# A change to a kernel

A Trainium2 kernel in Tile. Each change is traced through the code before it is run; then its result is given, and at the end why.

## The inputs

From the reference program:

~~~python
D_MODEL = 1024
BATCH = 1
SEQ = 256
DEPTH = 2
HEAD_DIM = 64
Q_BLOCK = 128
NSA_HEADS = 8
NSA_KV_HEADS = 2
CMP_LEN = 32
CMP_STRIDE = 16
CMP_HIDDEN = 256
SLC_LEN = 64
SLC_TOPN = 16
NSA_WINDOW = 512
FORCE_SCORE = 1e4
SB_HEADS = 4
SWA_HEADS = 4
SWA_KV_HEADS = 2
SWA_WINDOW = 128
NUM_BUCKETS = 32
MAX_DISTANCE = 128
N_BIAS_HEADS = NSA_HEADS + SWA_HEADS
D_FF = 2816
NORM_EPS = 1e-6
NEG_INF = -1e30
N_BRANCHES = 3
SPLIT_SIZES = (
    NSA_HEADS * HEAD_DIM,
    NSA_KV_HEADS * HEAD_DIM, NSA_KV_HEADS * HEAD_DIM,
    NSA_KV_HEADS * HEAD_DIM, NSA_KV_HEADS * HEAD_DIM,
    NSA_KV_HEADS * HEAD_DIM, NSA_KV_HEADS * HEAD_DIM,
    3 * NSA_HEADS,
    SB_HEADS * HEAD_DIM, SB_HEADS * HEAD_DIM, SB_HEADS * HEAD_DIM,
    SWA_HEADS * HEAD_DIM, SWA_KV_HEADS * HEAD_DIM, SWA_KV_HEADS * HEAD_DIM,
    N_BRANCHES * D_MODEL,
)
D_IN = sum(SPLIT_SIZES)
SPLIT_POINTS = tuple(int(p) for p in np.cumsum(SPLIT_SIZES)[:-1])
GRID_W = 64
CTX_LEN = 256
EPS = 1e-6
def setup_inputs(seed=0):
    out = dict(first_inputs(seed))
    for name, value in second_inputs(seed + 1).items():
        if name != "x":
            out[name + "_2"] = value
    return out
def setup_inputs(seed=0):
    import zlib
    import numpy as np
    out = dict(_drawn_inputs(seed))
    spreads = {}
    factors = {'ffn1_norm': 3.906,
     'mix_norm': 3.49,
     'nsa_q_norm': 8.0,
     'nsa_k_norm': 8.0,
     'swa_q_norm': 8.0,
     'swa_k_norm': 8.0,
     'swa_sinks': 62.592,
     'ffn2_norm': 4.733,
     'norm_mix_g_2': 4.305,
     'norm_mlp_g_2': 25.041,
     'hy_conv_b_2': 4.547,
     'attn_sink_2': 8.0,
     'final_g_2': 20.576,
     'ret_log_rate_2': 27.712,
     'od_w_in_2': 8.0,
     'od_w_out_2': 8.0}
    for name, (base, spread) in spreads.items():
        noise = np.random.default_rng([zlib.crc32(name.encode()), seed]).standard_normal(out[name].shape)
        drawn = base * np.exp(spread * noise) if base else spread * noise
        out[name] = jnp.asarray(drawn.astype(out[name].dtype))
    for name, factor in factors.items():
        out[name] = (out[name] * factor).astype(out[name].dtype)
    return out
~~~

## The kernel

This version passes the check below. Parts that the changes do not touch are left out, as marked.

~~~python
import math
from contextlib import ExitStack
import numpy as np
import concourse.bacc as bacc
import concourse.bass as bass
import concourse.tile as tile
from concourse import mybir
from concourse.bass_utils import run_bass_kernel_spmd
F32 = mybir.dt.float32
F32R = mybir.dt.float32r
AF = mybir.ActivationFunctionType
ALU = mybir.AluOpType
AX = mybir.AxisListType
PS = bass.MemoryType.PSUM
DRAM = bass.MemoryType.DRAM
D = 1024
S = 256
F1 = 2816
F2 = 4096
# ... lines 20 to 25 stand in the diff
    c["ident"] = np.eye(128, dtype=np.float32)
    i = np.arange(384)
    dist = 255 - i
    d = np.maximum(dist, 0)
    df = np.maximum(d, 1).astype(np.float32)
    large = 16 + (np.log(df / np.float32(16)) / np.float32(math.log(8.0)) * np.float32(16)).astype(np.int32)
    bucket = np.where(d < 16, d, np.minimum(large, 31))
    c["onehot"] = (np.arange(32)[:, None] == bucket[None, :]).astype(np.float32)
    rm = np.zeros((12, 384), np.float32)
# ... lines 35 to 39 left out
    c["pick"] = ((p[:, None] // 32 % 2 == np.arange(64)[None, :] // 32)
                 & (p[:, None] % 32 == np.arange(64)[None, :] % 32)).astype(np.float32)
    c["rowvalid"] = (p[:, None] >= 31).astype(np.float32)
# ... lines 43 to 62 left out
    th = 2 * np.pi * t[:, None] * (np.arange(256)[None, :] + 0.5) / 512
    cs = np.stack([np.cos(th), -np.sin(th)], 0)
# ... lines 65 to 72 left out
class Net:
    def __init__(self, ctx, nc, tc, a):
# ... lines 75 to 77 left out
        self.wp = pool("wp", 3)
        self.act = pool("act", 1)
        self.sm = pool("sm", 4)
        self.acc = pool("acc", 4, space=PS)
        self.tp = pool("tp", 4, space=PS)
# ... lines 83 to 93 left out
    def setup(self):
        nc, a = self.nc, self.a
        self.fill, self.every, self.ticks = [], 1, 0
        self.x = self.act.tile([128, 2, D], F32, name="x")
        xs = a["x"].rearrange("b (t p) d -> p (b t) d", p=128)
        nc.sync.dma_start(self.x[:, :, 0:512], xs[:, :, 0:512])
        self.ident = self.const.tile([128, 128], F32, name="k_ident")
        nc.scalar.dma_start(self.ident, a["c_ident"])
# ... lines 102 to 104 left out
        ps = self.tp.tile([128, 16], F32, name="tp")
        nc.tensor.transpose(ps, v0, self.ident[:16, :16])
        self.v0 = self.const.tile([128, 16], F32, name="v0T")
        nc.vector.tensor_copy(self.v0, ps)
        self.mhalf = self.const.tile([128, 32], F32, name="mhalf")
        nc.vector.memset(self.mhalf, -0.5)
        self.ones = self.const.tile([128, 128], F32, name="ones")
        nc.vector.memset(self.ones, 1.0)
    def setup_rest(self):
        nc, a = self.nc, self.a
        ld = nc.gpsimd.dma_start
        va = self.act.tile([128, 128], F32, name="junk", bufs=2)
        nc.vector.memset(va, 0.0)
        r = 0
        self.vrow = {}
# ... lines 120 to 142 left out
        ps = self.tp.tile([128, 2, 128], F32, name="tp")
        nc.tensor.transpose(ps[:, 0], va, self.ident)
        nc.tensor.transpose(ps[:, 1], vb, self.ident)
        self.va = self.const.tile([128, 128], F32, name="vaT")
# ... lines 147 to 151 left out
        self.rowvalid = self.load_const("rowvalid")
        self.pick = self.load_const("pick")
# ... lines 154 to 160 left out
    def drain_fill(self):
        while self.fill:
            self.fill.pop(0)()
    def gain(self, name, l):
        if name == "ffn1_norm":
            return self.v0[:, 8 * l:8 * l + 8]
        r = self.vrow[name] + 8 * l
        return self.va[:, r:r + 8]
    def wload(self, src, k0, nk, c0, cn):
        nc = self.nc
        shape = [128, 2, 512] if cn > 256 else [128, 4, 256]
        raw = self.wp.tile(shape, F32, name="wraw", bufs=4)
        hi = self.wp.tile(shape, F32R, name="whi")
# ... lines 174 to 183 left out
    def gemm(self, lhs, nk, src, c0, cn, nt, k_base=0, mid=None, done=None, skew=(False, False)):
        nc = self.nc
        out = [self.acc.tile([128, 512], F32, name="acc") for _ in range(nt)]
# ... lines 187 to 189 left out
        while i < len(plan):
# ... lines 191 to 195 left out
            part = []
# ... lines 197 to 216 left out
    def gemm_t(self, hT, nk, src, c0, cn, tok, skew=False):
        nc = self.nc
        nt = tok.stop - tok.start
        out = [self.acc.tile([128, 512], F32, name="acc")[:, :nt] for _ in range(cn // 128)]
# ... lines 221 to 224 left out
        while i < len(plan):
            n = group if i == 0 and skew else 1
            part = []
# ... lines 228 to 249 left out
    def rstd(self, ss, n, inv_n, out=None):
        nc = self.nc
        ms = self.sm.tile([128, 32], F32, name="ms")
        nc.vector.tensor_scalar(ms[:, :n], ss, inv_n, EPS, op0=ALU.mult, op1=ALU.add)
        r = out if out is not None else self.sm.tile([128, 32], F32, name="rs")
        nc.gpsimd.tensor_tensor(r[:, :n], ms[:, :n], self.mhalf[:, :n], op=ALU.pow)
        return r
    def row_stats(self, x, ss, h, nt=2):
# ... lines 258 to 261 left out
    def row_rstd(self, ss, nt=2):
# ... lines 263 to 268 left out
            ps = self.tp.tile([128, 2, 256], F32, name="tp")
# ... lines 270 to 283 left out
    def prep(self, x, w):
        hi = self.b1.tile([128, 8, 256], F32R, name="hT_hi")
        lo = self.b1.tile([128, 8, 256], F32R, name="hT_lo")
        ss = self.sm.tile([128, 4, 2], F32, name="ss")
# ... lines 288 to 290 left out
        def finish():
            lhs = lambda kt, t: (hi[:, kt, t * 128:t * 128 + 128], lo[:, kt, t * 128:t * 128 + 128])
            return lhs, self.row_rstd(ss)
        return half, finish
    def prep_mod(self, x, m, tok, kind, xA):
        nc = self.nc
        ss = self.sm.tile([128, 4, 2], F32, name="ss")
        def half(h):
            for kp in (2 * h, 2 * h + 1):
                ps = self.tp.tile([128, 2, 256], F32, name="tp")
                for j in range(2):
                    kt = 2 * kp + j
                    for t in range(2):
                        nc.tensor.transpose(ps[:, j, t * 128:t * 128 + 128], x[:, t, kt * 128:kt * 128 + 128], self.ident)
                    nc.scalar.activation(xA[:, kt], ps[:, j], AF.Copy, scale=m[:, tok, kind + 1, kt:kt + 1])
            self.row_stats(x, ss, h)
        def finish(hi, lo, col0):
            r = self.row_rstd(ss)
            dg = self.act.tile([128, 2, 128], F32, name="junk", bufs=2)
            ps = self.tp.tile([128, 2, 128], F32, name="tp")
            for t in range(2):
                nc.vector.tensor_scalar(dg[:, t], self.ident, r[:, t:t + 1], None, op0=ALU.mult)
                nc.tensor.matmul(ps[:, t], self.ones, dg[:, t], start=True, stop=True)
            rb = self.act.tile([128, 1, 256], F32, name="rb", bufs=2)
            nc.scalar.copy(rb[:, 0], ps.rearrange("p t k -> p (t k)"))
            cols = slice(col0, col0 + 256)
            for kp in range(4):
                ks = slice(2 * kp, 2 * kp + 2)
                nc.vector.tensor_mul(xA[:, ks], xA[:, ks], rb.to_broadcast([128, 2, 256]))
                for kt in (2 * kp, 2 * kp + 1):
                    sh = m[:, tok, kind, kt:kt + 1]
                    nc.scalar.activation(hi[:, kt, cols], xA[:, kt], AF.Identity, bias=sh)
                    nc.vector.scalar_tensor_tensor(lo[:, kt, cols], xA[:, kt], sh, hi[:, kt, cols].bitcast(F32),
                                                   op0=ALU.add, op1=ALU.subtract)
        return half, finish
    def residual(self, x, lhs, nk, src, f, nxt=None):
        nc = self.nc
        for h in range(2):
            def done(t, acc):
                xs = x[:, t, h * 512:h * 512 + 512]
                nc.vector.scalar_tensor_tensor(xs, acc, f, xs, op0=ALU.mult, op1=ALU.add)
            self.gemm(lhs, nk, src, h * 512, 512, 2, done=done, mid=(lambda: nxt[0](0)) if nxt and h == 1 else None)
        if nxt:
            nxt[0](1)
    def ffn(self, x, pre, wg, wu, wd, nxt, hook):
        nc, tc = self.nc, self.tc
        lhs, r = pre[1]()
        with tc.tile_pool(name="ffn", bufs=2) as fp:
# ... lines 339 to 341 left out
            for c0 in range(0, F1, 512):
                cn = min(512, F1 - c0)
                nb = cn // 128
                g = self.gemm(lhs, 8, wg, c0, cn, 2)
                u = self.gemm(lhs, 8, wu, c0, cn, 2)
                for t in range(2):
                    sg = fp.tile([128, 512], F32, name="sg")
                    nc.scalar.activation(sg[:, :cn], g[t][:, :cn], AF.Silu, scale=r[:, t:t + 1])
# ... lines 350 to 352 left out
                    ps = self.tp.tile([128, 4, 128], F32, name="tp")
                    for b in range(nb):
                        nc.tensor.transpose(ps[:, b], av[:, b * 128:b * 128 + 128], self.ident)
                    sl = (slice(None), slice(c0 // 128, c0 // 128 + nb), slice(t * 128, t * 128 + 128))
                    nc.scalar.copy(ahi[sl], ps[:, :nb])
# ... lines 358 to 363 left out
            self.drain_fill()
        return nxt
    def bias_strips(self):
# ... lines 367 to 369 left out
        with self.tc.tile_pool(name="bs", bufs=1) as bp:
            oh = bp.tile([32, 384], F32, name="oh")
            nc.sync.dma_start(oh, a["c_onehot"])
            rm = bp.tile([12, 384], F32, name="rm")
            nc.sync.dma_start(rm, a["c_rmask"])
            rb = bp.tile([32, 12], F32, name="rb")
            nc.sync.dma_start(rb, a["rel_bias"])
            ps = self.tp.tile([128, 512], F32, name="tp")
            nc.tensor.matmul(ps[:12, :384], rb, oh, start=True, stop=True)
            row = bp.tile([12, 384], F32, name="brow")
            nc.vector.tensor_add(row, ps[:12, :384], rm)
# ... lines 381 to 387 stand in the diff
        return t
    def head_stats(self, mp, src, n, r):
        nc = self.nc
        ss = self.sm.tile([128, 2, 8], F32, name="hs")
        for t in range(2):
            sq = self.act.tile([128, 8, 64], F32, name="junk", bufs=2)
            nc.scalar.activation(sq[:, :n], src[:, t].rearrange("p (h d) -> p h d", d=64), AF.Square)
            nc.vector.tensor_reduce(ss[:, t, :n], sq[:, :n], axis=AX.X, op=ALU.add)
        ms = self.sm.tile([128, 2, 8], F32, name="hm")
        nc.vector.tensor_scalar(ms[:, :, :n], ss[:, :, :n], 1.0 / 64, EPS, op0=ALU.mult, op1=ALU.add)
        nc.gpsimd.tensor_tensor(r, ms[:, :, :n],
                                self.mhalf[:, :2 * n].rearrange("p (t h) -> p t h", t=2), op=ALU.pow)
# ... lines 400 to 406 stand in the diff
    def normed_q(self, mp, src, n, gain, name):
        nc = self.nc
        r = self.sm.tile([128, 2, 8], F32, name="hr")
        self.head_stats(mp, src, n, r[:, :, :n])
        v = src.rearrange("p t (h d) -> p t h d", d=64)
        nc.vector.tensor_mul(v, v, r[:, :, :n, None].to_broadcast([128, 2, n, 64]))
        qT = mp.tile([128, n // 2, 256], F32, name=name, bufs=1)
        for i in range(0, n // 2, 2):
            ps = self.tp.tile([128, 2, 256], F32, name="tp")
            for j in range(2):
                for t in range(2):
                    nc.tensor.transpose(ps[:, j, t * 128:t * 128 + 128], src[:, t, (i + j) * 128:(i + j) * 128 + 128],
                                        self.ident)
            nc.scalar.activation(qT[:, i:i + 2], ps, AF.Copy, scale=gain)
        return qT
    def normed_k(self, mp, src, name):
        nc = self.nc
        r = self.sm.tile([128, 2, 8], F32, name="hr")
        self.head_stats(mp, src, 2, r[:, :, :2])
        kd = mp.tile([128, 2, 2, 2, 64], F32, name="kdup", bufs=1)
        for j in range(2):
            for t in range(2):
                nc.vector.tensor_mul(kd[:, t, :, j], src[:, t].rearrange("p (g d) -> p g d", d=64),
                                     r[:, t, :2, None].to_broadcast([128, 2, 64]))
        return kd
    def put_halves(self, dst0, dst1, ps, gain):
        nc = self.nc
        nc.scalar.activation(dst0, ps[0:64], AF.Copy, scale=gain[0:64])
        nc.vector.tensor_scalar(dst1, ps[64:128], gain[64:128], None, op0=ALU.mult)
    def mixer_consts(self):
        nc = self.nc
        self.KT = self.b1.tile([128, 2, 2, 2, 256], F32, name="KT")
        self.KS = self.b1.tile([128, 2, 2, 256], F32, name="KS")
        self.KC = self.b1.tile([128, 2, 2, 16], F32, name="KC")
        self.PC = self.b1.tile([128, 2, 4, 2, 16], F32, name="PC")
# ... lines 442 to 448 stand in the diff
        for kv in range(2):
            ps = self.tp.tile([128, 2, 2, 64], F32, name="tp")
            for g in range(2):
                for t in range(2):
                    for par in range(2):
# ... lines 454 to 512 stand in the diff
            ps = self.tp.tile([128, 2, 128], F32, name="tp")
            for t in range(2):
                nc.tensor.transpose(ps[:, t], kd[:, t, g].rearrange("p j d -> p (j d)"), self.ident)
            ps = ps.rearrange("p t k -> p (t k)")
            self.put_halves(dst(0, 64, g, 0), dst(64, 128, g, 1), ps, gain)
    def put_split(self, hi, lo, src):
        self.nc.scalar.copy(hi, src)
        self.nc.vector.tensor_sub(lo, src, hi.bitcast(F32))
    def nsa(self, mp, t, g, qT, strip, sc, vs, vw, vc, gates, yhi, ylo):
# ... lines 522 to 525 left out
        S = mp.tile([128, 4, 2, nk], F32, name="big", bufs=4)
        for pr in range(2):
            q = qT[:, 2 * g + pr, tok]
            if t == 0:
                ps = self.tp.tile([128, 2, 2, 128], F32, name="tp")
                nc.tensor.matmul(ps, q, self.KT[:, g, :, :, 0:128], start=True, stop=True)
                for b in range(2):
                    nc.vector.scalar_tensor_tensor(S[:, 2 * pr:2 * pr + 2, b], ps[:, :, b], 0.125, strip[:, 2 * pr:2 * pr + 2, 128:256],
                                                   op0=ALU.mult, op1=ALU.add)
            else:
                for hp in range(2):
                    ps = self.tp.tile([128, 2, 256], F32, name="tp")
                    nc.tensor.matmul(ps, q, self.KT[:, g, hp], start=True, stop=True)
                    hl = 2 * pr + hp
                    nc.vector.scalar_tensor_tensor(S[:, hl], ps, 0.125, strip[:, hl:hl + 1, 0:256].to_broadcast([128, 2, 256]),
                                                   op0=ALU.mult, op1=ALU.add)
        psc = self.tp.tile([128, 2, 32], F32, name="tp")
        for pr in range(2):
            nc.tensor.matmul(psc[:, pr], qT[:, 2 * g + pr, tok], self.KC[:, g].rearrange("p h n -> p (h n)"), start=True, stop=True)
        C = mp.tile([128, 4, 16], F32, name="C", bufs=2)
        nc.vector.scalar_tensor_tensor(C, psc.rearrange("p a (h n) -> p (a h) n", n=16), 0.125, sc[:, t], op0=ALU.mult, op1=ALU.add)
        mx = self.sm.tile([128, 12], F32, name="mx")
        nc.vector.tensor_reduce(mx[:, 0:4], C, axis=AX.X, op=ALU.max)
        nc.vector.tensor_reduce(mx[:, 4:12].rearrange("p (h b) -> p h b", b=2), S, axis=AX.X, op=ALU.max)
        nm = self.sm.tile([128, 12], F32, name="nm")
        nc.vector.tensor_scalar(nm, mx, -1.0, None, op0=ALU.mult)
        sm = self.sm.tile([128, 12], F32, name="sme")
        nc.vector.tensor_tensor(C, C, nm[:, 0:4, None].to_broadcast([128, 4, 16]), op=ALU.add)
        nc.scalar.activation(C, C, AF.Exp)
        nc.vector.tensor_reduce(sm[:, 0:4], C, axis=AX.X, op=ALU.add)
        for hl in range(4):
            for b in range(2):
                i = 4 + 2 * hl + b
                nc.scalar.activation(S[:, hl, b], S[:, hl, b], AF.Exp, bias=nm[:, i:i + 1], accum_out=sm[:, i:i + 1])
        w = self.sm.tile([128, 12], F32, name="wsm")
        nc.vector.reciprocal(w, sm)
        nc.vector.tensor_mul(w[:, 0:4], w[:, 0:4], gates[:, t, 0, 4 * g:4 * g + 4])
        for b in range(2):
            nc.vector.tensor_mul(w[:, 4 + b:12:2], w[:, 4 + b:12:2], gates[:, t, 1 + b, 4 * g:4 * g + 4])
# ... lines 565 to 570 left out
        PT = mp.tile([128, 2 * nb, 4, 128], F32, name="big", bufs=4)
        per = 4 // (2 * nb)
        for h0 in range(0, 4, per):
            ps = self.tp.tile([128, per, 2 * nb, 128], F32, name="tp")
            for j in range(per):
                for b in range(2):
                    for kb in range(nb):
                        nc.tensor.transpose(ps[:, j, b * nb + kb], S[:, h0 + j, b, kb * 128:kb * 128 + 128], self.ident)
            dst = PT[:, :, h0:h0 + per].rearrange("p b h t -> p h b t")
            if (h0 // per) % 2 == 0:
                nc.scalar.copy(dst, ps)
            else:
                nc.vector.tensor_copy(dst, ps)
        psc = self.tp.tile([32, 4, 128], F32, name="tp")
        for hl in range(4):
            nc.tensor.transpose(psc[:, hl], pc[:, hl].rearrange("p g n -> p (g n)"), self.ident)
        pcT = mp.tile([32, 4, 128], F32, name="pcT", bufs=1)
        nc.scalar.copy(pcT, psc)
        y = self.tp.tile([128, 2, 128], F32, name="tp")
        for e in range(2):
            o = y[64 * e:64 * e + 64]
            nc.tensor.matmul(o, vc, pcT[:, e::2], start=True, stop=False)
# ... lines 593 to 596 left out
        self.put_split(yhi[:, 2 * g:2 * g + 2, tok], ylo[:, 2 * g:2 * g + 2, tok], y)
    def stick(self, mp, skT, sv, yhi, ylo):
        nc = self.nc
        Z = mp.tile([128, 4, 384], F32, name="big", bufs=4)
        for pr in range(2):
            ps = self.tp.tile([128, 2, 256], F32, name="tp")
            nc.tensor.matmul(ps, skT[:, pr, 0:128], self.SQ[:, pr], start=True, stop=True)
            nc.scalar.activation(Z[:, 2 * pr:2 * pr + 2, 0:256], ps, AF.Copy, scale=0.125)
            ps = self.tp.tile([128, 2, 128], F32, name="tp")
# ... lines 606 to 610 left out
        E = mp.tile([128, 4, 384], F32, name="big", bufs=4)
        nc.scalar.activation(E, Z, AF.Abs)
        nc.scalar.activation(E, E, AF.Exp, scale=-1.0)
        nc.scalar.activation(E, E, AF.Ln, bias=1.0)
        nc.vector.scalar_tensor_tensor(E, Z, 0.0, E, op0=ALU.max, op1=ALU.add)
        for pr in range(2):
            h = slice(2 * pr, 2 * pr + 2)
            ps = self.tp.tile([128, 2, 256], F32, name="tp")
# ... lines 619 to 621 left out
        ps = self.tp.tile([128, 4, 128], F32, name="tp")
# ... lines 623 to 625 left out
        y = self.tp.tile([128, 2, 256], F32, name="tp")
# ... lines 627 to 632 left out
        self.put_split(yhi[:, 4:6], ylo[:, 4:6], y)
    def swa(self, mp, t, wqT, strip, wv, sink, yhi, ylo):
# ... lines 635 to 638 left out
        S = mp.tile([128, 4, nk], F32, name="big", bufs=4)
        if t == 0:
            ps = self.tp.tile([128, 4, 128], F32, name="tp")
            for pr in range(2):
                nc.tensor.matmul(ps[:, 2 * pr:2 * pr + 2], wqT[:, pr, tok], self.KS[:, pr, :, 0:128], start=True, stop=True)
            nc.vector.scalar_tensor_tensor(S, ps, 0.125, strip[:, :, 128:256], op0=ALU.mult, op1=ALU.add)
        else:
            for pr in range(2):
                ps = self.tp.tile([128, 2, 256], F32, name="tp")
                nc.tensor.matmul(ps, wqT[:, pr, tok], self.KS[:, pr], start=True, stop=True)
                nc.vector.scalar_tensor_tensor(S[:, 2 * pr:2 * pr + 2], ps, 0.125, strip[:, 2 * pr:2 * pr + 2], op0=ALU.mult, op1=ALU.add)
# ... lines 650 to 652 left out
        PT = mp.tile([128, nb, 4, 128], F32, name="big", bufs=4)
        per = 4 // nb
        for h0 in range(0, 4, per):
            ps = self.tp.tile([128, per, nb, 128], F32, name="tp")
            for j in range(per):
                for kb in range(nb):
                    nc.tensor.transpose(ps[:, j, kb], S[:, h0 + j, kb * 128:kb * 128 + 128], self.ident)
            nc.scalar.copy(PT[:, :, h0:h0 + per].rearrange("p b h t -> p h b t"), ps)
        y = self.tp.tile([128, 2, 128], F32, name="tp")
# ... lines 662 to 666 left out
        self.put_split(yhi[:, 6:8, tok], ylo[:, 6:8, tok], y)
    def softmax_sink(self, S, rows, sink):
        nc = self.nc
        mx = self.sm.tile([128, 4], F32, name="smx")
        nc.vector.tensor_reduce(mx, S, axis=AX.X, op=ALU.max)
        nc.vector.tensor_tensor(mx, mx, sink, op=ALU.max)
        nm = self.sm.tile([128, 4], F32, name="snm")
        nc.vector.tensor_scalar(nm, mx, -1.0, None, op0=ALU.mult)
        sm = self.sm.tile([128, 4], F32, name="ssm")
        for h, row in enumerate(rows):
            nc.scalar.activation(row, row, AF.Exp, bias=nm[:, h:h + 1], accum_out=sm[:, h:h + 1])
        es = self.sm.tile([128, 4], F32, name="ses")
        nc.vector.tensor_add(es, sink, nm)
        nc.scalar.activation(es, es, AF.Exp)
        nc.vector.tensor_add(sm, sm, es)
        w = self.sm.tile([128, 4], F32, name="sw")
        nc.vector.reciprocal(w, sm)
        return w
    def mixer(self, x, l, pre, nxt):
        nc, tc, a = self.nc, self.tc, self.a
        lhs, r = pre[1]()
        gain = lambda n: self.va[:, self.vrow[n] + l:self.vrow[n] + l + 1]
        w = a["w_in"][l]
        with tc.tile_pool(name="mix", bufs=1) as mp:
            sink = mp.tile([128, 4], F32, name="sink")
            nc.sync.dma_start(sink, a["swa_sinks"][l:l + 1].to_broadcast([128, 4]))
            strips = [self.strip(mp, 0), self.strip(mp, 4)]
            sc = mp.tile([128, 2, 2, 4, 16], F32, name="sc")
            nc.gpsimd.memset(sc, NEG)
            for g in range(2):
                nc.vector.tensor_copy(sc[:, g, 0, :, 0:7], strips[g][:, :, 159:256:16])
                nc.vector.tensor_copy(sc[:, g, 1, :, 0:15], strips[g][:, :, 31:256:16])
            yhi = mp.tile([128, 8, 256], F32R, name="yhi")
            ylo = mp.tile([128, 8, 256], F32R, name="ylo")
# ... lines 701 to 720 stand in the diff
                for j in range(2):
                    for t in range(2):
                        nc.tensor.transpose(ps[:, j, t * 128:t * 128 + 128], sqk[:, t, i * 256 + j * 128:i * 256 + j * 128 + 128], self.ident)
                if i == 0:
                    nc.scalar.copy(self.SQ[0:64, :, 0], ps[0:64])
                    nc.vector.tensor_copy(self.SQ[64:128, :, 1], ps[64:128])
                else:
                    nc.scalar.copy(skT, ps)
            svq = self.nat(mp, w, 1816, 512, lhs, r, "svq")
            self.stick(mp, skT, svq[:, :, 0:256], yhi, ylo)
            wqT = self.normed_q(mp, svq[:, :, 256:512], 4, gain("swa_q_norm"), "wqT")
            wkv = self.nat(mp, w, 2328, 256, lhs, r, "wkv")
            kd = self.normed_k(mp, wkv[:, :, 0:128], "kd")
            self.key_tiles(kd, lambda p0, p1, g, hp: self.KS[p0:p1, g, hp], gain("swa_k_norm"))
# ... lines 735 to 750 stand in the diff
                acc = self.gemm(lambda kt, t: (yhi[:, kt, t * 128:t * 128 + 128], ylo[:, kt, t * 128:t * 128 + 128]),
                                nk, src, h * 512, 512, 2, k_base=k0)
# ... lines 753 to 774 stand in the diff
                self.split_T(M, h, None, mhi, mlo)
            nxt = nxt()
            self.residual(x, lambda kt, t: (mhi[:, kt, t * 128:t * 128 + 128], mlo[:, kt, t * 128:t * 128 + 128]),
                          8, a["w_out"][l], 0.5, nxt)
        return nxt
    def ada_setup(self):
        nc = self.nc
        th = self.sm.tile([128, 16], F32, name="cth16", bufs=1)
        cv = self.vb[:, 71:87]
        nc.scalar.activation(th, cv, AF.Tanh, scale=0.5)
        nc.vector.tensor_scalar(th, th, 1.0, 0.5, op0=ALU.add, op1=ALU.mult)
        self.cT = self.const.tile([128, 8, 32], F32, name="cT")
        nc.vector.memset(self.cT, 0.0)
        for tok in range(2):
            nc.vector.tensor_mul(self.cT[:, :, tok], cv[:, tok * 8:tok * 8 + 8], th[:, tok * 8:tok * 8 + 8])
        self.mods = [self.dram.tile([2, 6 * D], F32, name="mods%d" % i) for i in range(2)]
    def ada(self, i, grp):
# ... lines 792 to 794 left out
        def step(kt, hf):
            if kt == 0 and hf == 0:
                st["ps"] = self.tp.tile([128, 512], F32, name="tp")
# ... lines 798 to 803 left out
            raw = self.wp.tile([128, 1024], F32, name="wraw", bufs=4)
            c0 = grp * 2048 + hf * 1024
            nc.sync.dma_start(raw, w[kt * 128:kt * 128 + 128, c0:c0 + 1024])
            for cc in range(2):
                c = 2 * hf + cc
                nc.tensor.matmul(ps[32 * c:32 * c + 32], self.cT[:, kt], raw[:, cc * 512:cc * 512 + 512],
# ... lines 810 to 817 left out
    def mod_columns(self, i):
        nc = self.nc
        raw = self.act.tile([96, 128], F32, name="modraw", bufs=1)
        nc.gpsimd.dma_start(raw, self.mods[i].rearrange("t (k d) -> (t k) d", d=128))
        ps = self.tp.tile([128, 96], F32, name="tp")
        nc.tensor.transpose(ps, raw, self.ident[:96, :96])
        m = self.const.tile([128, 2, 6, 8], F32, name="modT%d" % i)
        nc.vector.tensor_copy(m.rearrange("p t m k -> p (t m k)"), ps)
        for kind, n in ((1, "norm_mix_g_2"), (4, "norm_mlp_g_2")):
            r = self.vrow[n] + 8 * i
            for t in range(2):
                nc.vector.scalar_tensor_tensor(m[:, t, kind], m[:, t, kind], 1.0, self.va[:, r:r + 8],
                                               op0=ALU.add, op1=ALU.mult)
        return m
    def mod_row(self, pool, i, tok, kind, name):
        t = pool.tile([128, D], F32, name=name) if pool else name
        self.nc.gpsimd.dma_start(t, self.mods[i][tok:tok + 1, kind * D:kind * D + D].to_broadcast([128, D]))
        return t
    def add_gated(self, xs, acc, gate):
        nc = self.nc
        tmp = self.act.tile([128, 512], F32, name="junk", bufs=2)
        nc.vector.tensor_mul(tmp, acc, gate)
        nc.vector.tensor_add(xs, xs, tmp)
    def sine(self, pool, arg):
# ... lines 842 to 845 left out
        nc.vector.tensor_scalar(k, k, magic, None, op0=ALU.add)
        nc.vector.tensor_scalar(k, k, -magic, None, op0=ALU.add)
        c1 = 6.28125
        nc.vector.scalar_tensor_tensor(arg, k, -c1, arg, op0=ALU.mult, op1=ALU.add)
        nc.vector.scalar_tensor_tensor(arg, k, -(2 * math.pi - c1), arg, op0=ALU.mult, op1=ALU.add)
# ... lines 851 to 853 left out
    def hyena_filter(self):
# ... lines 855 to 857 left out
        with tc.tile_pool(name="hyf", bufs=1) as hp:
            zT = self.load_to(hp, eng=nc.gpsimd, src=a["c_hyz"], shape=[33, 256], name="hyz")
            tn = self.load_to(hp, eng=nc.gpsimd, src=a["c_hyt"], shape=[128, 2], name="hyt")
            w1 = self.load_to(hp, eng=nc.gpsimd, src=a["hy_w1_2"][0], shape=[33, 64], name="hyw1")
            w2 = self.load_to(hp, eng=nc.gpsimd, src=a["hy_w2_2"][0], shape=[64, 64], name="hyw2")
            w3 = self.load_to(hp, eng=nc.gpsimd, src=a["hy_w3_2"][0], shape=[64, 1024], name="hyw3")
            dec = self.load_to(hp, eng=nc.gpsimd, src=a["hy_decay_2"].rearrange("l two d -> l (two d)").to_broadcast([128, 1024]), shape=[128, 1024], name="hydec")
# ... lines 865 to 867 left out
                ps = self.tp.tile([64, 256], F32, name="tp")
# ... lines 869 to 879 left out
                    ps = self.tp.tile([128, 512], F32, name="tp")
# ... lines 881 to 884 left out
            ps = self.tp.tile([128, 4], F32, name="tp")
# ... lines 886 to 898 left out
            pr = self.tp.tile([1, 512], F32, name="tp")
# ... lines 900 to 908 left out
                    ps = self.tp.tile([128, 512], F32, name="tp")
# ... lines 910 to 913 left out
    def even(self, x, ctx, hT, m, new_hT):
# ... lines 915 to 917 left out
        lhs = lambda kt, t: (xh[:, kt, t * 128:t * 128 + 128], xl[:, kt, t * 128:t * 128 + 128])
        with tc.tile_pool(name="even", bufs=1) as ep:
            big = lambda: ep.tile([128, 4, 512], F32, name="b8", bufs=5)
            yhi = ep.tile([128, 8, 512], F32R, name="yhi")
            ylo = ep.tile([128, 8, 512], F32R, name="ylo")
# ... lines 923 to 925 left out
            kv = ep.tile([128, 4, 256], F32, name="kv")
# ... lines 927 to 948 left out
            kd = ep.tile([128, 4, 2, 2, 64], F32, name="b4", bufs=4)
# ... lines 950 to 954 left out
                ps = self.tp.tile([128, 512], F32, name="tp")
# ... lines 956 to 959 left out
            qT = big()
            for i in range(4):
                ps = self.tp.tile([128, 512], F32, name="tp")
# ... lines 963 to 965 left out
            def attend(t):
# ... lines 967 to 969 left out
                o = self.tp.tile([128, 8, 64], F32, name="tp")
                wt = self.sm.tile([128, 8], F32, name="aw")
                for i in range(4):
# ... lines 973 to 976 left out
                        ps = self.tp.tile([128, 2, 256], F32, name="tp")
# ... lines 978 to 983 left out
                            ps = self.tp.tile([128, 512], F32, name="tp")
# ... lines 985 to 993 left out
                    sm = self.sm.tile([128, 2], F32, name="asm")
# ... lines 995 to 1003 left out
                        ps = self.tp.tile([128, per, nb, 128], F32, name="tp")
# ... lines 1005 to 1020 left out
                ps = self.tp.tile([128, 4, 128], F32, name="tp")
# ... lines 1022 to 1046 left out
                ps = self.tp.tile([128, 512], F32, name="tp")
# ... lines 1048 to 1064 left out
                        ps = self.tp.tile([128, 512], F32, name="tp")
# ... lines 1066 to 1077 left out
                    ps = self.tp.tile([128, 2, 256], F32, name="tp")
# ... lines 1079 to 1098 left out
    def out_gated(self, x, ctx, lhs, nk, src, rows, pres=None, new_hT=None):
# ... lines 1100 to 1120 left out
    def mlp(self, x, ctx, hT, i, make_pres=None, new_hT=None):
        nc, tc, a = self.nc, self.tc, self.a
        w1, w2 = a["mlp_w1_2"][i], a["mlp_w2_2"][i]
# ... lines 1124 to 1127 left out
        with tc.tile_pool(name="mlp", bufs=1) as mp:
            rows = [self.mod_row(mp, i, tok, 5, "gm%d" % tok) for tok in range(2 if ctx is not None else 1)]
            for part in range(F2 // 512 // nchunk):
                parts = []
                for ch in range(nchunk):
# ... lines 1133 to 1136 left out
                    for c, acc in enumerate(accs):
                        rl = mp.tile([128, ntok], F32, name="rl", bufs=2)
                        nc.scalar.activation(rl, acc, AF.Relu)
                        sq = mp.tile([128, ntok], F32, name="sq", bufs=2)
# ... lines 1141 to 1144 left out
                lhs = lambda kt, t: tuple(p[:, kt % 4, t * 128:t * 128 + 128] for p in parts[kt // 4])
# ... lines 1146 to 1150 left out
    def odd(self, x, hT, m, new_hT):
# ... lines 1152 to 1154 left out
        lhs = lambda kt, t: (xh[:, kt, t * 128:t * 128 + 128], xl[:, kt, t * 128:t * 128 + 128])
        lat = lambda kt, t: lhs(kt, t + 2)
        with tc.tile_pool(name="odd", bufs=1) as op:
            yhi = op.tile([128, 16, 256], F32R, name="yhi")
            ylo = op.tile([128, 16, 256], F32R, name="ylo")
# ... lines 1160 to 1181 left out
            for h in range(4):
# ... lines 1183 to 1197 left out
                    st = op.tile([128, 512], F32, name="strip", bufs=2)
# ... lines 1199 to 1206 left out
                        ps = self.tp.tile([128, 2, 256], F32, name="tp")
# ... lines 1208 to 1215 left out
                for r in range(2):
                    g = self.gemm(lat, 8, w, 4096 + r * 2048 + h * 512, 512, 2)
                    sT, plan = sts[r]
                    for t in range(2):
# ... lines 1220 to 1222 left out
                        o = self.tp.tile([128, 512], F32, name="tp")
# ... lines 1224 to 1227 left out
                        ss = self.sm.tile([128, 32], F32, name="oss")
# ... lines 1229 to 1236 left out
                    ps = self.tp.tile([128, 4, 128], F32, name="tp")
# ... lines 1238 to 1248 left out
    def second(self, x, out):
        nc, tc, a = self.nc, self.tc, self.a
        m0, m1 = self.modT
        with tc.tile_pool(name="h2", bufs=1) as hp:
# ... lines 1253 to 1259 left out
            with tc.tile_pool(name="pre", bufs=1) as pp:
                for t, tok, c0 in ((ctx, 1, 0), (x, 0, 256)):
                    xA = pp.tile([128, 8, 256], F32, name="xA%d" % tok)
                    half, finish = self.prep_mod(t, m0, tok, 0, xA)
# ... lines 1264 to 1277 left out
            ss = self.sm.tile([128, 4, 2], F32, name="ss")
# ... lines 1279 to 1285 left out
def body(nc, tc, a, out, stage=None):
    with ExitStack() as ctx:
        net = Net(ctx, nc, tc, a)
        x = net.x
        with tc.tile_pool(name="b1", bufs=1) as net.b1:
# ... lines 1291 to 1321 left out
~~~

## The check

Each version is built for the chip and then run in the instruction-level simulator with its race detector on. The run must end, and the outputs must be finite and agree with the reference within bounds. A version can fail by a data race, a semaphore race, a deadlock, NaN or inf, wrong values, a read of memory that it has not written, or a refusal by the build. The simulator fills memory that was never written with NaN and refuses most reads of bytes that still belong to an earlier tile. Tile gives a tile its slot at its first write; tiles of one tag take their slots in the order in which the code first writes them, while other ready work may be reordered; a deadlock over slots is found when the kernel is built.

## Change 1, to the kernel above

~~~diff
--- before.py
+++ after.py
@@ -20,6 +20,7 @@
 NEG = -1e30
 EPS = 1e-6
 L = 256
+NAT = 5
 def consts():
     c = {}
     p = np.arange(128)
@@ -381,7 +382,7 @@
             nc.gpsimd.dma_start(once, row)
             nc.gpsimd.dma_start(self.bscratch, once.rearrange("(o h) i -> o (h i)", o=1).to_broadcast([128, 12 * 384]))
     def strip(self, pool, h0):
-        t = pool.tile([128, 4, 256], F32, name="strip", bufs=2)
+        t = pool.tile([128, 4, 256], F32, name="strip", bufs=3)
         b = self.bscratch
         self.nc.sync.dma_start(t, bass.AP(tensor=b.tensor, offset=b.offset + h0 * 384 + 127,
                                           ap=[[12 * 384 - 1, 128], [384, 4], [1, 256]]))
@@ -400,7 +401,7 @@
     def nat(self, mp, w, c0, cn, lhs, r, name):
         nc = self.nc
         acc = self.gemm(lhs, 8, w, c0, cn, 2)
-        o = mp.tile([128, 2, 512], F32, name="nat", bufs=4)
+        o = mp.tile([128, 2, 512], F32, name="nat", bufs=NAT)
         for t in range(2):
             nc.scalar.activation(o[:, t, :cn], acc[t][:, :cn], AF.Copy, scale=r[:, t:t + 1])
         return o[:, :, :cn]
@@ -442,7 +443,7 @@
         self.SQ = self.b1.tile([128, 2, 2, 256], F32, name="SQ")
         for t in (self.KT, self.KS, self.KC, self.PC, self.SQ):
             nc.gpsimd.memset(t, 0.0)
-    def compress(self, mp, kv1, l):
+    def compress(self, mp, kv1, l, out):
         nc, a = self.nc, self.a
         A = self.act.tile([128, 2, 2, 128], F32, name="junk", bufs=2)
         ide = self.ident.rearrange("p (i two) -> p two i", two=2)
@@ -454,59 +455,57 @@
                         nc.tensor.matmul(ps[par * 64:par * 64 + 64, g, t], kv1[:, t, kv * 128 + g * 64:kv * 128 + g * 64 + 64],
                                          ide[:, par], start=True, stop=True)
             nc.scalar.copy(A[:, kv].rearrange("p g (t i) -> p g t i", t=2), ps)
-        B = mp.tile([128, 16, 2, 2, 16], F32, name="nat", bufs=4)
+        B = mp.tile([128, 16, 2, 2, 16], F32, name="nat", bufs=NAT)
         nc.gpsimd.memset(B, 0.0)
         for j in range(16):
             pos = self.vb[:, 36 + l * 16 + j:37 + l * 16 + j]
             nc.vector.tensor_scalar(B[:, j, :, :, 0:15], A[:, :, :, j:j + 113:8], pos, None, op0=ALU.add)
         hp = self.tp.tile([128, 256], F32, name="tp")
-        w1 = [a["nsa_cmp_%s_w1" % n][l].rearrange("(j p) m -> p j m", p=128) for n in "kv"]
         w2 = mp.tile([128, 2, 2, 64], F32, name="cw2", bufs=1)
         for kv, n in enumerate("kv"):
-            nc.sync.dma_start(w2[:, kv], a["nsa_cmp_%s_w2" % n][l].rearrange("(h p) m -> p h m", p=128))
-        for q in range(4):
-            raws = []
-            for kv in range(2):
-                raw = self.wp.tile([128, 4, 256], F32, name="wraw", bufs=4)
-                nc.sync.dma_start(raw, w1[kv][:, q * 4:q * 4 + 4])
-                raws.append(raw)
+            nc.gpsimd.dma_start(w2[:, kv], a["nsa_cmp_%s_w2" % n][l].rearrange("(h p) m -> p h m", p=128))
+        def part(kv, q):
+            raw = self.wp.tile([128, 4, 256], F32, name="wraw", bufs=4)
+            w1 = a["nsa_cmp_%s_w1" % "kv"[kv]][l].rearrange("(j p) m -> p j m", p=128)
+            nc.sync.dma_start(raw, w1[:, q * 4:q * 4 + 4])
             for jj in range(4):
                 j = q * 4 + jj
-                for kv in range(2):
-                    c = 32 * (2 * (j % 2) + kv)
-                    nc.tensor.matmul(hp[c:c + 32], B[:, j, kv].rearrange("p g n -> p (g n)"), raws[kv][:, jj],
-                                     start=j < 2, stop=j >= 14)
-        hs = mp.tile([128, 256], F32, name="chs", bufs=1)
-        nc.scalar.copy(hs, hp)
-        pt = self.tp.tile([128, 2, 2, 32], F32, name="tp")
-        for h in range(2):
-            nc.tensor.matmul(pt[:, h].rearrange("p v n -> p (v n)"), hs[:, h * 128:h * 128 + 128], self.pick, start=True, stop=True)
-        th = mp.tile([128, 2, 2, 32], F32, name="cth", bufs=1)
-        nc.scalar.activation(th, pt, AF.Tanh, scale=0.5)
-        hid = mp.tile([128, 2, 2, 32], F32, name="chid", bufs=1)
-        nc.vector.scalar_tensor_tensor(hid, th, 1.0, pt, op0=ALU.add, op1=ALU.mult)
-        po = self.tp.tile([32, 2, 64], F32, name="tp")
-        for kv in range(2):
+                c = 32 * (2 * (j % 2) + kv)
+                nc.tensor.matmul(hp[c:c + 32], B[:, j, kv].rearrange("p g n -> p (g n)"), raw[:, jj],
+                                 start=j < 2, stop=j >= 14)
+        def finish():
+            hs = mp.tile([128, 256], F32, name="chs", bufs=1)
+            nc.scalar.copy(hs, hp)
+            pt = self.tp.tile([128, 2, 2, 32], F32, name="tp")
             for h in range(2):
-                nc.tensor.matmul(po[:, kv], hid[:, h, kv], w2[:, kv, h], start=h == 0, stop=h == 1)
-        c = mp.tile([32, 2, 64], F32, name="cc", bufs=1)
-        nc.scalar.activation(c, po, AF.Copy, scale=0.5)
-        kc, vc = c[:, 0], c[:, 1]
-        sq = mp.tile([32, 64], F32, name="csq", bufs=1)
-        ss = self.sm.tile([128, 32], F32, name="css")
-        nc.scalar.activation(sq, kc, AF.Square, accum_out=ss[:32, 0:1])
-        ms = self.sm.tile([128, 32], F32, name="ms")
-        nc.vector.tensor_scalar(ms[:32, :1], ss[:32, :1], 1.0 / 64, EPS, op0=ALU.mult, op1=ALU.add)
-        r = self.sm.tile([128, 32], F32, name="rs")
-        nc.gpsimd.tensor_tensor(r[:32, :1], ms[:32, :1], self.mhalf[:32, :1], op=ALU.pow)
-        kd = mp.tile([32, 2, 64], F32, name="ckd", bufs=1)
-        for j in range(2):
-            nc.vector.tensor_scalar(kd[:, j], kc, r[:32, 0:1], None, op0=ALU.mult)
-        ps = self.tp.tile([128, 2, 16], F32, name="tp")
-        nc.tensor.transpose(ps.rearrange("p g n -> p (g n)"), kd.rearrange("p j d -> p (j d)"), self.ident[:32, :32])
-        kn = self.va[:, self.vrow["nsa_k_norm"] + l:self.vrow["nsa_k_norm"] + l + 1]
-        self.put_halves(self.KC[0:64, :, 0], self.KC[64:128, :, 1], ps, kn)
-        return vc
+                nc.tensor.matmul(pt[:, h].rearrange("p v n -> p (v n)"), hs[:, h * 128:h * 128 + 128], self.pick, start=True, stop=True)
+            th = mp.tile([128, 2, 2, 32], F32, name="cth", bufs=1)
+            nc.scalar.activation(th, pt, AF.Tanh, scale=0.5)
+            hid = mp.tile([128, 2, 2, 32], F32, name="chid", bufs=1)
+            nc.vector.scalar_tensor_tensor(hid, th, 1.0, pt, op0=ALU.add, op1=ALU.mult)
+            po = self.tp.tile([32, 2, 64], F32, name="tp")
+            for kv in range(2):
+                for h in range(2):
+                    nc.tensor.matmul(po[:, kv], hid[:, h, kv], w2[:, kv, h], start=h == 0, stop=h == 1)
+            c = mp.tile([32, 2, 64], F32, name="cc", bufs=1)
+            nc.scalar.activation(c, po, AF.Copy, scale=0.5)
+            kc, vc = c[:, 0], c[:, 1]
+            sq = mp.tile([32, 64], F32, name="csq", bufs=1)
+            ss = self.sm.tile([128, 32], F32, name="css")
+            nc.scalar.activation(sq, kc, AF.Square, accum_out=ss[:32, 0:1])
+            ms = self.sm.tile([128, 32], F32, name="ms")
+            nc.vector.tensor_scalar(ms[:32, :1], ss[:32, :1], 1.0 / 64, EPS, op0=ALU.mult, op1=ALU.add)
+            r = self.sm.tile([128, 32], F32, name="rs")
+            nc.gpsimd.tensor_tensor(r[:32, :1], ms[:32, :1], self.mhalf[:32, :1], op=ALU.pow)
+            kd = mp.tile([32, 2, 64], F32, name="ckd", bufs=1)
+            for j in range(2):
+                nc.vector.tensor_scalar(kd[:, j], kc, r[:32, 0:1], None, op0=ALU.mult)
+            ps = self.tp.tile([128, 2, 16], F32, name="tp")
+            nc.tensor.transpose(ps.rearrange("p g n -> p (g n)"), kd.rearrange("p j d -> p (j d)"), self.ident[:32, :32])
+            kn = self.va[:, self.vrow["nsa_k_norm"] + l:self.vrow["nsa_k_norm"] + l + 1]
+            self.put_halves(self.KC[0:64, :, 0], self.KC[64:128, :, 1], ps, kn)
+            out.append(vc)
+        return [lambda kv=kv, q=q: part(kv, q) for q in range(4) for kv in range(2)] + [finish]
     def key_tiles(self, kd, dst, gain):
         nc = self.nc
         for g in range(2):
@@ -701,20 +700,9 @@
             kv1 = self.nat(mp, w, 512, 512, lhs, r, "kv1")
             kd = self.normed_k(mp, kv1[:, :, 256:384], "kd")
             self.key_tiles(kd, lambda p0, p1, g, hp: self.KT[p0:p1, g, hp, 0], gain("nsa_k_norm"))
-            kv2 = self.nat(mp, w, 1024, 280, lhs, r, "kv2")
-            kd = self.normed_k(mp, kv2[:, :, 0:128], "kd")
-            self.key_tiles(kd, lambda p0, p1, g, hp: self.KT[p0:p1, g, hp, 1], gain("nsa_k_norm"))
-            gates = mp.tile([128, 2, 3, 8], F32, name="gates")
-            nc.scalar.activation(gates.rearrange("p t b h -> p t (b h)"), kv2[:, :, 256:280], AF.Tanh, scale=0.5)
-            nc.vector.tensor_scalar(gates, gates, 1.0, 0.5, op0=ALU.add, op1=ALU.mult)
-            nc.vector.tensor_scalar(gates[:, 0, 0], gates[:, 0, 0], self.rowvalid, None, op0=ALU.mult)
-            q = self.nat(mp, w, 0, 512, lhs, r, "q")
-            qT = self.normed_q(mp, q, 8, gain("nsa_q_norm"), "qT")
+            vc = []
+            self.fill, self.every = self.compress(mp, kv1, l, vc), 2
             sqk = self.nat(mp, w, 1304, 512, lhs, r, "sqk")
-            vc = self.compress(mp, kv1, l)
-            for g in range(2):
-                for t in range(2):
-                    self.nsa(mp, t, g, qT, strips[g], sc[:, g], kv1[:, :, 384:512], kv2[:, :, 128:256], vc, gates, yhi, ylo)
             skT = mp.tile([128, 2, 256], F32, name="skT")
             for i in range(2):
                 ps = self.tp.tile([128, 2, 256], F32, name="tp")
@@ -735,16 +723,29 @@
             ws = self.strip(mp, 8)
             for t in range(2):
                 self.swa(mp, t, wqT, ws, wkv[:, :, 128:256], sink, yhi, ylo)
+            q = self.nat(mp, w, 0, 512, lhs, r, "q")
+            qT = self.normed_q(mp, q, 8, gain("nsa_q_norm"), "qT")
+            kv2 = self.nat(mp, w, 1024, 280, lhs, r, "kv2")
+            kd = self.normed_k(mp, kv2[:, :, 0:128], "kd")
+            self.key_tiles(kd, lambda p0, p1, g, hp: self.KT[p0:p1, g, hp, 1], gain("nsa_k_norm"))
+            gates = mp.tile([128, 2, 3, 8], F32, name="gates")
+            nc.scalar.activation(gates.rearrange("p t b h -> p t (b h)"), kv2[:, :, 256:280], AF.Tanh, scale=0.5)
+            nc.vector.tensor_scalar(gates, gates, 1.0, 0.5, op0=ALU.add, op1=ALU.mult)
+            nc.vector.tensor_scalar(gates[:, 0, 0], gates[:, 0, 0], self.rowvalid, None, op0=ALU.mult)
+            self.drain_fill()
+            for g in range(2):
+                for t in range(2):
+                    self.nsa(mp, t, g, qT, strips[g], sc[:, g], kv1[:, :, 384:512], kv2[:, :, 128:256], vc[0], gates, yhi, ylo)
             bg = {}
             def gate(b, h):
                 acc = self.gemm(lhs, 8, w, 2584 + b * 1024 + h * 512, 512, 2)
-                g = mp.tile([128, 2, 512], F32, name="bg", bufs=4)
+                g = mp.tile([128, 2, 512], F32, name="nat", bufs=NAT)
                 r2 = mp.tile([128, 2], F32, name="rhalf", bufs=2)
                 nc.vector.tensor_scalar(r2, r[:, :2], 0.5, None, op0=ALU.mult)
                 for t in range(2):
                     nc.scalar.activation(g[:, t], acc[t], AF.Tanh, scale=r2[:, t:t + 1])
                 bg[b, h] = g
-            M = mp.tile([128, 2, D], F32, name="big", bufs=4)
+            M = mp.tile([128, 2, D], F32, name="M")
             ups = ((a["w_up_nsa"][l], 0, 4), (a["w_up_sb"][l], 4, 2), (a["w_up_swa"][l], 6, 2))
             def merge(b, h):
                 src, k0, nk = ups[b]
@@ -753,22 +754,19 @@
                 g = bg.pop((b, h))
                 for t in range(2):
                     m = M[:, t, h * 512:h * 512 + 512]
-                    if b == 0:
+                    if b == 1:
                         nc.vector.scalar_tensor_tensor(m, g[:, t], 1.0, acc[t], op0=ALU.add, op1=ALU.mult)
                     else:
                         nc.vector.scalar_tensor_tensor(g[:, t], g[:, t], 1.0, acc[t], op0=ALU.add, op1=ALU.mult)
                         nc.vector.tensor_add(m, m, g[:, t])
-            for b in range(2):
+            for b in (1, 2, 0):
                 for h in range(2):
                     gate(b, h)
-            merge(0, 0)
-            merge(0, 1)
-            gate(2, 0)
-            gate(2, 1)
-            merge(1, 0)
-            merge(1, 1)
-            merge(2, 0)
-            merge(2, 1)
+                if b:
+                    for h in range(2):
+                        merge(b, h)
+            for h in range(2):
+                merge(0, h)
             mhi = mp.tile([128, 8, 256], F32R, name="yhi")
             mlo = mp.tile([128, 8, 256], F32R, name="ylo")
             for h in range(2):
~~~

### Trace

1. Hunks in order.
 - `NAT = 5`: a module constant.
 - `strip`: tag "strip" goes from 2 to 3 slots.
 - `nat`: tag "nat" goes from 4 to NAT slots.
 - `compress`: takes `out`; B moves to NAT slots; the w2 DMA moves from the sync to the gpsimd queue; the loop becomes eight `part` closures plus `finish`, touching "wraw", PSUM tag "tp" (hp, pt, po, ps) and KC.
 - `mixer`: the kv2, gates, q and nsa blocks move behind swa; `self.fill` carries compress.
 - `gate`: tiles move from "bg" (4 slots) to "nat".
 - M: moves from "big" to a tag of its own.
 - `merge`: branch order becomes 1, 2, 0, with b == 1 initialising M.

2. Does the strip count suffice? strips[0] and strips[1] are read by `self.nsa(... strips[g] ...)`, now after `ws = self.strip(mp, 8)`. All three are live at ws. With `bufs=3` ws has its own slot; two would have closed a cycle.

3. "nat" slots, in first-write order: kv1, B, sqk, svq, wkv, q, kv2, then six gate tiles. The first five fill the five slots. q is sixth and needs a release: sqk's last reads are the transposes and copies into `self.SQ` and `skT`, all earlier than q. svq ends with stick and `normed_q`, wkv with the two swa calls, also earlier.
 kv2 is seventh. In code order at that moment kv1, q or its successor, and possibly B are live: three at most. B's last reader is the part with q=3, kv=1, called at the latest in `drain_fill()`, while the next "nat" writer after kv2 is gate(1,0), behind that drain.
 At gate(1,0), nsa has been written in full, so kv1 and kv2 depend only on earlier work. Gates then live two at a time, each pair popped by its merges: (1,0),(1,1); (2,0),(2,1); (0,0),(0,1). No release waits for a later tile.

4. Space, bytes per partition. nat is 2*512*4 = 4096; B is 16*2*2*16*4 = 4096, so it fits the slot. Before: nat 4*4096, bg 4*4096, strip 2*4096 = 40960. After: nat 5*4096 = 20480, strip 3*4096 = 12288, M 2*1024*4 = 8192, total 40960. The "big" tag keeps its 4 slots; M was 8192 there, and nsa's S at t=1 is 4*2*256*4 = 8192, so its maximum is unchanged. Growth is zero.

5. PSUM: does holding hp long starve "tp"? hp is first written by part(0,0), popped in a later gemm or at the drain, and is freed after `nc.scalar.copy(hs, hp)`. Three slots stay for the blocks in between. Printed uses there: `normed_q`, `key_tiles` and the SQ/skT block hold one at a time. stick and swa use score tiles and y; some of their lines are left out, but the named tiles do not show four needed at once. nsa, with ps, psc and y, comes after hp is gone. finish, when popped, adds pt while hp is ending, and po overlaps pt only. acc is another tag, 4 banks of its own. No cycle follows.

6. hp accumulation. part(0,0): j = 0,1,2,3 gives c = 0, 64, 0, 64 with start on j = 0 and 1. part(1,0) gives c = 32, 96, 32, 96 likewise. A middle one, part(0,2), j = 8..11, has no start and goes to c = 0 and 64. The last, part(1,3), j = 12..15, stops at 14 and 15 at c = 32 and 96.
 Does a start in kv = 1 wipe kv = 0's sums, now that four kv=0 matmuls precede it? The Trainium skill's PSUM page says that a first matmul clears bits only over the bank times the 32-partition quadrants written. Each c is its own quadrant with M = 2*16 = 32, so the four groups are independent. The gemm groups open around a popped part live in acc banks. Closed.

7. "wraw": each part holds one raw, 4*256*4 = 4096 bytes, against two before. The part's raw is written and read entirely within one call, and a gemm's raw feeds its hi/lo conversion. Slots come in code order, so each release lies in earlier code. The body of the gemm loop is left out; a pop there places whole calls only.

8. Are the closures bound correctly? The list uses `kv=kv, q=q` defaults; `part` recomputes w1 by `"kv"[kv]`. The order is q-major, kv inner, then finish, so finish is always last. `out.append(vc)` fills the mixer's list, and `vc[0]` is read after `self.drain_fill()`, so index 0 exists whatever the tick count. In finish, r, c and kd are local, and mixer's `r` is untouched for `gate`.

9. Who writes each moved read before nsa? KC by finish's `put_halves`, drained. KT half 1 by key_tiles on kv2, gates and qT: all above the drain or the nsa loop. kv1 remains live and normed_k writes kd, not its source. "kdup" has one slot: KT0's kd, KS's kd and KT1's kd each end in their key_tiles before the next. A ("junk") is consumed by B's 16 tensor_scalar writes within compress; B's unused column is zeroed by the memset before them.

10. Is anything lost by `self.fill, self.every = ..., 2`? If the list held ada steps they would vanish. `ffn` ends with `self.drain_fill()`, so the list is empty after an ffn; whether the body sets it between ffn and mixer is left out, as is how `every` is set again. A stale `every` of 2 can only change the pace of the pops in a later ffn, which drains at its end.

11. The w2 DMA on gpsimd: fp32 to fp32, HBM to SBUF, no transpose, legal for that queue. Its reader is po in finish, ordered through the tile w2.

12. Merge order. merge(1,0) and merge(1,1) write both halves of M through `if b == 1`; then b = 2 adds, then the final loop does merge(0,h). Loop `if b:` skips 0 once, so each (b,h) is popped exactly once. Sums differ only by fp32 rounding order. yhi/ylo rows 0:4, 4:6 and 6:8 are written by nsa, stick and swa before any merge. mhi on tag "yhi" follows the last merge read. M is read by split_T afterwards.

13. Weighing: the riskiest access is the long hold of hp and B across other blocks; step 3's release order, `drain_fill()` before nsa and the separate quadrants close it. The remaining doubt is the left-out gemm loop and body, for `fill`. The forecast is a pass.

Verdict before the run: it passes the check (chance of passing: 85 in 100).

### Result

The version passed the check.

## Why change 1 passed

A near version deadlocked:

~~~text
DeadlockException: Deadlock detected!
Tile strip_2344 (needed by I-2345, InstDMACopy from kernel.py::387) is waiting for a slot of tag 'strip' (without tag= or offset=, a tile's tag is its name) of pool 'mix' (bufs=2); all of that tag's slots are held by strip_1835, strip_1837.
Tile rhalf_3513 (needed by I-3514, InstTensorScalarPtr from kernel.py::744) is waiting for a slot of tag 'rhalf' (without tag= or offset=, a tile's tag is its name) of pool 'mix' (bufs=2); all of that tag's slots are held by rhalf_3307, rhalf_3386.
[cut]
~~~

From that version to this one:

~~~diff
--- before.py
+++ after.py
@@ -21,5 +21,5 @@
 EPS = 1e-6
 L = 256
-NAT = 6
+NAT = 5
 def consts():
     c = {}
@@ -383,5 +383,5 @@
             nc.gpsimd.dma_start(self.bscratch, once.rearrange("(o h) i -> o (h i)", o=1).to_broadcast([128, 12 * 384]))
     def strip(self, pool, h0):
-        t = pool.tile([128, 4, 256], F32, name="strip", bufs=2)
+        t = pool.tile([128, 4, 256], F32, name="strip", bufs=3)
         b = self.bscratch
         self.nc.sync.dma_start(t, bass.AP(tensor=b.tensor, offset=b.offset + h0 * 384 + 127,
@@ -746,5 +746,5 @@
                     nc.scalar.activation(g[:, t], acc[t], AF.Tanh, scale=r2[:, t:t + 1])
                 bg[b, h] = g
-            M = mp.tile([128, 2, D], F32, name="big", bufs=4)
+            M = mp.tile([128, 2, D], F32, name="M")
             ups = ((a["w_up_nsa"][l], 0, 4), (a["w_up_sb"][l], 4, 2), (a["w_up_swa"][l], 6, 2))
             def merge(b, h):
~~~

The easiest break was the "strip" tag. The change moves the `self.nsa(... strips[g] ...)` calls behind `ws = self.strip(mp, 8)`, so `strips[0]` and `strips[1]` still await their last reads when the third strip is first written. `bufs=3` in `strip` gives ws its own slot.

The near version kept `bufs=2`. Its message says `strip_2344`, needed by an `InstDMACopy`, waits while `strip_1835` and `strip_1837` hold all of the tag's slots. Those two are likely the strips made at the top of `mixer`, and `strip_2344` likely ws. Their release needs the nsa reads. nsa needs q and kv2, whose gemms stand after swa, and tiles of one tag are first written in code order, so the later "tp" and "big" tiles of `normed_q`, `key_tiles` and nsa queue behind those of swa, whose S is first written from ws. The rule is the stated slot rule, and the message shows the full tag. The `rhalf` line is likely a consequence: its holders are used by gates further on.

Before the change two slots sufficed because all four nsa calls stood ahead of ws.

`NAT` and the tag of M also differ between the versions; no run separates them, but the first wait printed is on "strip".

On a chip. No chip run of this version is shown, and a pass in the simulator leaves that open.

The trace in hindsight. The forecast was right. Step 2 decided it: all three strips live at ws, and two slots would close a cycle, as the near version's message bears out. Step 4's 40960 recounts on both sides: 16384 + 16384 + 8192 and 20480 + 12288 + 8192.

Step 5 is false in "finish, when popped, adds pt while hp is ending, and po overlaps pt only": `nc.scalar.copy(hs, hp)` is hp's last read and precedes pt's first write, and `hid` is pt's last reader and precedes po's first matmul, so data dependence keeps each pair apart.

Steps 5, 7 and 10 rested on left-out lines of stick, swa, gemm and body; the pass settles their doubts over slots and fill.

To carry over. When a block that reads pooled tiles is moved behind a later allocation of the same tag, count the tiles of that tag still awaiting reads at that allocation and compare with `bufs`.
